# A change to a kernel

A Trainium2 kernel in raw Bass. Each change is traced through the code before it is run; then its result is given, and at the end why.

## The inputs

From the reference program:

~~~python
D_MODEL = 1024
BATCH = 1
SEQ = 256
DEPTH = 2
N_BRANCH = 4
D_BRANCH = 256
S5_GROUP = 16
S5_GROUPS = D_BRANCH // S5_GROUP
S5_STATE = 64
HEAD_DIM = 64
FOX_HEADS = D_BRANCH // HEAD_DIM
SB_HEADS = D_BRANCH // HEAD_DIM
Q_BLOCK = 128
CONV_WIDTH = 31
D_FF = 2816
N_EXPERTS = 8
TOP_K = 2
D_FF_EXPERT = 2816
N_DENSE = (DEPTH + 1) // 2
N_MOE = DEPTH // 2
EPS = 1e-6
N_S5_IN = D_BRANCH
N_FOX_QKV = 3 * D_BRANCH
N_FOX_F = FOX_HEADS
N_CONV_IN = 2 * D_BRANCH
N_SB_QKV = 3 * D_BRANCH
N_GATES = N_BRANCH * D_MODEL
D_PROJ = N_S5_IN + N_FOX_QKV + N_FOX_F + N_CONV_IN + N_SB_QKV + N_GATES
SPLIT_POINTS = [N_S5_IN,
                N_S5_IN + N_FOX_QKV,
                N_S5_IN + N_FOX_QKV + N_FOX_F,
                N_S5_IN + N_FOX_QKV + N_FOX_F + N_CONV_IN,
                N_S5_IN + N_FOX_QKV + N_FOX_F + N_CONV_IN + N_SB_QKV]
kernel_name = "hybrid_s5_fox_conformer_stickbreak_moe"
~~~

The reference program's inputs, by name, type and shape:

~~~text
x: float32 [1, 256, 1024]
g_mix: float32 [2, 1024]
w_in: float32 [2, 1024, 6404]
b_forget: float32 [2, 4]
fox_q_gain: float32 [2, 64]
fox_k_gain: float32 [2, 64]
sb_q_gain: float32 [2, 64]
sb_k_gain: float32 [2, 64]
s5_lam_re: float32 [2, 16, 64]
s5_lam_im: float32 [2, 16, 64]
s5_log_dt: float32 [2, 16]
s5_b_re: float32 [2, 16, 64, 16]
s5_b_im: float32 [2, 16, 64, 16]
s5_c_re: float32 [2, 16, 16, 64]
s5_c_im: float32 [2, 16, 16, 64]
s5_d: float32 [2, 256]
s5_w_glu: float32 [2, 256, 256]
conv_w: float32 [2, 31, 256]
conv_b: float32 [2, 256]
conv_ln_g: float32 [2, 256]
conv_ln_b: float32 [2, 256]
w_branch: float32 [2, 4, 256, 1024]
w_out: float32 [2, 1024, 1024]
g_ffn: float32 [2, 1024]
ffn_w1: float32 [1, 1024, 2816]
ffn_w3: float32 [1, 1024, 2816]
ffn_w2: float32 [1, 2816, 1024]
router_w: float32 [1, 1024, 8]
router_b: float32 [1, 8]
moe_w1: float32 [1, 8, 1024, 2816]
moe_w3: float32 [1, 8, 1024, 2816]
moe_w2: float32 [1, 8, 2816, 1024]
~~~

## The kernel

This version passes the check below. Parts that the changes do not touch are left out, as marked.

~~~python
from contextlib import ExitStack
import numpy as np
import concourse.bass as bass
from concourse import mybir
ALU = mybir.AluOpType
ACT = mybir.ActivationFunctionType
AX_X = mybir.AxisListType.X
F32 = mybir.dt.float32
F32R = mybir.dt.float32r
I32 = mybir.dt.int32
U32 = mybir.dt.uint32
P = 128
D = 1024
KT = D // P
SEQ = 256
NB = SEQ // P
DB = 256
# ... lines 18 to 22 left out
DFF = 2816
CH = 256
NCH = DFF // CH
NE = 8
# ... lines 27 to 35 left out
UNIT = 2048
# ... lines 37 to 85 left out
def build(nc, x, consts, params, router, w_in, w_branch, w_out, ffn_w1, ffn_w3, ffn_w2, moe_w1, moe_w3, moe_w2,
          out):
    with ExitStack() as ctx:
# ... lines 89 to 92 left out
        bank = [ctx.enter_context(nc.psum_tensor(f"bank{i}", [P, 512], F32)) for i in range(8)]
# ... lines 94 to 96 left out
        X = sb("X", [P, NB, D])
        H = sb("H", [P, NB, D])
# ... lines 99 to 132 left out
        route = sb("route", [P, 12, NB, NE])
# ... lines 134 to 138 left out
        with ExitStack() as mixers:
# ... lines 140 to 143 left out
            V = mixer_sb("V", [P, 2, NB, DB])
# ... lines 145 to 148 left out
        back = sb("back", [P, NB * P], F32R)
# ... lines 150 to 153 left out
        def par(l, name, a=0, b=None):
            lo_, hi_ = PARAM[name]
            return PR[:, l, lo_ + a:(hi_ if b is None else lo_ + b)]
# ... lines 157 to 166 left out
        stored = sem("stored")
# ... lines 168 to 177 left out
        turned_hi = sem("turned_hi")
        turned_lo = sem("turned_lo")
# ... lines 180 to 192 left out
        taken = sem("taken")
# ... lines 194 to 260 left out
        side_done = sem("side_done")
# ... lines 262 to 268 left out
        finished = sem("finished")
# ... lines 270 to 272 left out
        COLS = [IN_CONV, IN_CONV + DB, IN_S5] + [IN_FOX + DB * i for i in range(3)] + [IN_SB + DB * i for i in range(3)]
# ... lines 274 to 276 left out
        for l in range(2):
            src = [k_rows(w_in[l], 0, KT, c, DB) for c in COLS]
# ... lines 279 to 287 left out
            return t[:, s, :].rearrange("p (k c) -> p k c", k=nk)
        BASE = [0, MIX_UNITS + FFN_UNITS]
        DENSE0 = MIX_UNITS
# ... lines 291 to 296 stand in the diff
            eng.wait_ge(used[u.slot(j)], u.earlier(j) + 1)
        @block.sync
        def _(sp):
            for b in range(NB):
                sp.dma_start(X[:, b, :], x[0, b * P:(b + 1) * P, :]).then_inc(x_loaded[b], 16)
            sp.dma_start(C[:, 0:P + 1], consts[:, 0:P + 1]).then_inc(ident_loaded, 16)
            def load(u, j, src):
                s = u.slot(j)
                if not u.is_first(j):
                    sp.wait_ge(lo_ready[s], u.earlier(j))
                sp.dma_start(unit_view(raw, s, src.shape[1]), src).then_inc(raw_ready[s], 16)
            def load_ffn(base, steps, w1, w3, w2):
# ... lines 309 to 311 left out
                load(u, 0, w1[:, :, 0:CH])
                load(u, 1, w3[:, :, 0:CH])
                with sp.Fori(0, PAIRS) as i:
                    u = Units(base, steps + i * 2)
                    for m in range(2):
                        load(u, 2 + 3 * m, w1[:, :, bass.ds(i * (2 * CH) + (1 + m) * CH, CH)])
                        load(u, 3 + 3 * m, w3[:, :, bass.ds(i * (2 * CH) + (1 + m) * CH, CH)])
                        load(u, 4 + 3 * m, w2[:, bass.ds(i * 4 + 2 * m, 2), :])
                load(Units(base, steps), FFN_UNITS - 1, w2[:, 2 * NCH - 2:2 * NCH, :])
            def load_half(kind, half, g, src):
                if isinstance(g, int) and g == 0:
                    sp.wait_ge(lo_ready[kind], MIX_SPLITS)
                else:
                    sp.wait_ge(moe_lo[2 * kind + half], g)
                dst = raw[:, kind, half * UNIT // 2:(half + 1) * UNIT // 2]
                if kind < 2:
                    dst = dst.rearrange("p (k c) -> p k c", k=KT // 2)
                sp.dma_start(dst, src).then_inc(moe_raw[2 * kind + half], 16)
            def load_w1_w3(g, e, c0):
                for kind, w in enumerate((moe_w1, moe_w3)):
                    src = w[0, e].rearrange("(k p) n -> p k n", p=P)
                    for half in range(2):
                        load_half(kind, half, g, src[:, half * KT // 2:(half + 1) * KT // 2, bass.ds(c0, CH)])
            def load_w2(g, e, tile):
# ... lines 336 to 343 stand in the diff
                u = Units(BASE[l])
                for j, src in enumerate(mix_src[l]):
                    load(u, j, src)
                    if l == 0 and j == 0:
                        sp.dma_start(PR[:, 0, :], params[:, 0:N_PARAM]).then_inc(params_loaded[0], 16)
                    if l == 0 and j == 1:
                        sp.dma_start(C[:, P + 1:], consts[:, P + 1:]).then_inc(consts_loaded, 16)
                    if l == 0 and j == 2:
                        sp.dma_start(PR[:, 1, :], params[:, N_PARAM:]).then_inc(params_loaded[1], 16)
                        sp.dma_start(RT[:, :], router).then_inc(router_loaded, 16)
# ... lines 354 to 365 stand in the diff
                with sp.If(n_spill > t):
                    n = NE + t
                    e = sp.value_load(spill_i[0:1, 1 + t:2 + t], min_val=0, max_val=NE - 1)
# ... lines 369 to 377 stand in the diff
                s = u.slot(j)
                pool.wait_ge(hi_ready[s], u.earlier(j) + 1)
                pool.tensor_tensor(low[:, s, :], raw[:, s, :], high[:, s, :].bitcast(F32),
                                   ALU.subtract).then_inc(lo_ready[s], 1)
            step = Chain(pool, pool_step)
            def norm_root(r):
                for b in range(NB):
                    pool.wait_ge(squared, 4 * r + 2 * b + 1)
                    step(pool.tensor_scalar(stat[:, 4 + b:5 + b], stat[:, 2 * b:2 * b + 1], D * EPS, None, ALU.add))
                    pool.wait_ge(squared, 4 * r + 2 * b + 2)
                    step(pool.tensor_tensor(stat[:, 4 + b:5 + b], stat[:, 4 + b:5 + b], stat[:, 2 * b + 1:2 * b + 2], ALU.add))
                    pool.tensor_tensor(stat[:, 6 + b:7 + b], stat[:, 4 + b:5 + b], const("power"), ALU.pow).then_inc(rms_root, 1)
            pool.wait_ge(ident_loaded, 16)
            def split_rounds(a, b):
                with pool.Fori(0, b - a) as i:
# ... lines 393 to 405 left out
            def split_half(kind, half, g):
                i, cols = 2 * kind + half, slice(half * UNIT // 2, (half + 1) * UNIT // 2)
# ... lines 408 to 422 left out
            n_spill = pool.value_load(spill_i[0:1, 0:1], min_val=0, max_val=N_SPILL)
# ... lines 424 to 428 left out
        def _(act):
# ... lines 430 to 436 left out
            def split_half(kind, half, g):
                i, cols = 2 * kind + half, slice(half * UNIT // 2, (half + 1) * UNIT // 2)
# ... lines 439 to 443 left out
                act.activation(high[:, kind, cols], raw[:, kind, cols], ACT.Copy).then_inc(moe_hi[i], 1)
            def square_rows(r):
                for b in range(NB):
                    for half in range(2):
# ... lines 448 to 451 left out
                        cols = slice(half * 512, (half + 1) * 512)
                        act.activation(H[:, b, cols], X[:, b, cols], ACT.Square,
                                       accum_out=stat[:, 2 * b + half:2 * b + half + 1]).then_inc(squared, 1)
            def turn_high(t, base, gain):
                for k in range(KT):
                    if k % 2 == 0:
                        act.wait_ge(turned, 4 * t + k // 2 + 1)
                    act.activation(hT_hi[:, k, :], bank[base + k // 2][:, (k % 2) * SEQ:(k % 2 + 1) * SEQ], ACT.Copy,
                                   scale=0.5 if gain is None else gain[:, k:k + 1]).then_inc(turned_hi, 1)
            def s5_angles(l):
                a = [s5p[:, i, :] for i in range(20)]
                act.activation(a[0], par(l, "log_dt"), ACT.Exp).then_inc(s5_exp, 1)
# ... lines 464 to 468 left out
            def s5_operands(l):
                act.wait_ge(s5_turned, 2 * l + 1)
                act.activation(BT[:, :, :, :].rearrange("p a b c -> p (a b c)"), bank[6][:, :],
                               ACT.Copy).then_inc(s5_lhs, 1)
                act.wait_ge(s5_turned, 2 * l + 2)
                act.activation(CTt[:, 0, :], bank[7][:, 0:DB], ACT.Copy).then_inc(s5_lhs, 1)
                act.activation(CTt[:, 1, :], bank[7][:, DB:2 * DB], ACT.Copy, scale=-1.0).then_inc(s5_lhs, 1)
# ... lines 476 to 479 left out
            for l in range(2):
# ... lines 481 to 504 left out
                def take(i, dst, func=ACT.Copy, scale=1.0):
                    wait_products(act, mix, i)
                    act.activation(dst, halves(bank[PROJ_BANK[i]]), func, scale=scale).then_inc(taken, 1)
# ... lines 508 to 519 left out
                def gain_qk(kind):
                    for which in range(2):
                        act.wait_ge(qk_turned, 2 * (2 * l + kind) + which + 1)
                        b = bank[(6, 7, 5, 4)[2 * kind + which]]
                        g = par(l, ("fox_q", "fox_k", "sb_q", "sb_k")[2 * kind + which])
                        act.activation(qT[:, kind, which, :, :], halves(b), ACT.Copy, scale=g).then_inc(qk_gained, 1)
# ... lines 526 to 571 left out
                for u in range(MIX_UNITS):
# ... lines 573 to 580 left out
                            split_half(u + RING - MIX_UNITS, half, 0)
                    if u == 0:
                        if l:
                            act.wait_ge(ys_low, 4 * l)
# ... lines 585 to 593 stand in the diff
                        take(5, V[:, 0, :, :])
                    if u in (3, 4, 5, 6):
                        take_bu(2 * (u - 3))
# ... lines 597 to 608 stand in the diff
                    if u == 9:
                        act.wait_ge(conv_vare, l + 1)
                        act.activation(lnv[:, 1, :], lnv[:, 0, :], ACT.Sqrt).then_inc(conv_root, 1)
                        row_exp(0)
# ... lines 613 to 655 left out
                    if u == 27:
                        gates(7)
                    if u == MIX_UNITS - 5:
                        turn_high(3 * l + 1, 4, None)
# ... lines 660 to 666 stand in the diff
                        wait_products(act, u, j)
                        act.activation(silu[:, odd, :, :], halves(bank[2 * odd]), ACT.Silu).then_inc(silu_ready, 1)
                    def hidden_high(c, odd):
                        act.wait_ge(g_ready, c + 1)
                        act.activation(ys_hi[:, odd, :, :], gated_h[:, odd, :, :],
# ... lines 672 to 684 left out
                    with act.Fori(0, PAIRS) as i:
                        pair(i)
            for b in range(NB):
                act.activation(h_parts[0][:, b, :], H[:, b, :], ACT.Copy).then_inc(h_high, 1)
# ... lines 689 to 691 left out
            act.activation(route[:, 10, :, 0:1], route[:, 9, :, 0:1], ACT.Exp).then_inc(top_exp, 1)
            def gather_high(n, i, p, at=7):
# ... lines 694 to 698 left out
            def take_back(n):
                act.wait_ge(back_turned, n + 1)
                act.activation(back[:, :], bank[7][:, 0:NB * P], ACT.Copy).then_inc(side_done, 1)
            def y_high(n):
                act.wait_ge(moe_used[5], n * NCH + NCH)
                for half in range(2):
                    cols = slice(half * 512, (half + 1) * 512)
                    act.activation(y_parts[0][:, cols], bank[4 + half][:, :], ACT.Copy).then_inc(y_hi, 1)
            def hidden_high(g, odd):
                act.wait_ge(moe_turned, g + 1)
                act.activation(ys_hi[:, odd, 0, :], bank[6][:, 0:CH], ACT.Copy).then_inc(moe_g_hi, 1)
            def turn_of(n, p, carry, more):
                def step(c, odd, last=False):
                    g = n * NCH + c
                    at = c if isinstance(c, int) else None
# ... lines 714 to 719 left out
                    act.activation(silu[:, odd, 0, :], bank[2 * odd][:, 0:CH], ACT.Silu).then_inc(moe_silu, 1)
# ... lines 721 to 757 left out
            n_spill = act.value_load(spill_i[0:1, 0:1], min_val=0, max_val=N_SPILL)
# ... lines 759 to 769 left out
        def _(dve):
            step = Chain(dve, dve_step)
            tt, ts, stt = dve.tensor_tensor, dve.tensor_scalar, dve.scalar_tensor_tensor
            def scale_rows(r):
                for b in range(NB):
                    dve.wait_ge(rms_root, 2 * r + b + 1)
                    ts(H[:, b, :], X[:, b, :], stat[:, 6 + b:7 + b], float(D) ** 0.5, ALU.mult, ALU.mult).then_inc(normed, 1)
            def turn_low(t, base, gain):
                for k in range(KT):
                    dve.wait_ge(turned_hi, KT * t + k // 2 * 2 + 2)
                    stt(hT_lo[:, k, :], bank[base + k // 2][:, (k % 2) * SEQ:(k % 2 + 1) * SEQ],
                        0.5 if gain is None else gain[:, k:k + 1], hT_hi[:, k, :].bitcast(F32), ALU.mult,
                        ALU.subtract).then_inc(turned_lo, 1)
            s5a = [s5p[:, i, :] for i in range(20)]
            dt, mag, turn, arg, sin, hsin, t6, _, cos, are, aim, nre, den, kre, kim, t14, t15, t16, pc, ps = s5a
# ... lines 785 to 858 left out
            def s5_scan(l, pair):
# ... lines 860 to 884 left out
                tt(im, q[2], q[3], ALU.add).then_inc(s5_state, 1)
# ... lines 886 to 892 left out
            for l in range(2):
# ... lines 894 to 900 left out
                tt(f3, bank[4][:, 0:NB * NH].rearrange("p (b h) -> p b h", b=NB),
                   par(l, "b_forget").unsqueeze(1).to_broadcast([P, NB, NH]), ALU.add).then_inc(forget_in, 1)
# ... lines 903 to 913 left out
                step(stt(lf[:, 1, :], lf[:, 0, :], 0.0, lf[:, 3, :], ALU.min, ALU.subtract))
# ... lines 915 to 918 left out
                dve.wait_ge(taken, 13 * l + 2)
                step.mark(dve.memset(upad[:, :, 0:PAD], 0.0))
                step(stt(upad[:, :, PAD:], cs[:, :, :], 1.0, ca[:, :, :], ALU.add, ALU.mult))
                for tap in range(CONVW):
                    for c in range(CT):
                        w = par(l, "conv_w", c * CONVW + tap, c * CONVW + tap + 1)
# ... lines 925 to 927 left out
                        else:
                            step.mark(stt(ca[:, c, :], src, w, ca[:, c, :], ALU.mult, ALU.add))
                    step.settle()
                for c in range(CT):
                    ts(ca[:, c, :], ca[:, c, :], 0.5, par(l, "conv_b", c, c + 1), ALU.mult, ALU.add).then_inc(conv_sum, 1)
# ... lines 933 to 939 stand in the diff
                        ts(nrm[:, 0, which, :], nrm[:, 0, which, :], f, f * HD * EPS, ALU.mult, ALU.add).then_inc(qk_mean, 1)
                    dve.wait_ge(qk_root, 2 * l + kind + 1)
                    dve.wait_ge(qk_mean, 2 * (2 * l + kind + 1))
                    step(dve.reciprocal(nrm[:, 0, :, :], nrm[:, 1, :, :]))
                    for which in range(2):
                        v = qk[:, which, :, :].rearrange("p b (h d) -> p (b h) d", d=HD)
                        tt(v, v, nrm[:, 0, which, :].unsqueeze(2).to_broadcast([P, NB * NH, HD]),
                           ALU.mult).then_inc(qk_normed, 1)
                def ys_split(n, src, scale):
                    dve.wait_ge(ys_high, 4 * l + n + 1)
                    stt(ys_lo[:, n % 2, :, :], src, scale, ys_hi[:, n % 2, :, :].bitcast(F32), ALU.mult,
# ... lines 951 to 961 left out
                def soft(pair):
                    dve.wait_ge(z_ln, 2 * l + pair + 1)
                    for i in range(2):
                        step(stt(sc[:, i, :], bank[6 + i][:, 0:3 * P], 0.0, sc[:, i, :], ALU.max, ALU.add))
                        tt(sc[:, i, :], sc[:, i, :], const("keep"), ALU.mult).then_inc(z_soft, 1)
                def apply_gates(n, half):
                    buf = (G2, H)[n % 2]
                    for b in range(NB):
                        cols = slice(half * 512, (half + 1) * 512)
                        if half and b:
                            wait_products(dve, mix, 13 + 5 * n)
                        else:
                            dve.wait_ge(branch, 12 * l + 3 * n + 2 * half + b + 1)
                        dve.wait_ge(gate_tanh, 16 * l + 4 * n + 2 * half + b + 1)
                        if n == 0:
                            stt(M[:, b, cols], buf[:, b, cols], 1.0, bank[2 * half + b][:, :], ALU.add,
                                ALU.mult).then_inc(gated, 1)
                        else:
                            stt(buf[:, b, cols], buf[:, b, cols], 1.0, bank[2 * half + b][:, :], ALU.add,
                                ALU.mult).then_inc(gated, 1)
                            dve.wait_ge(gated, 16 * l + 4 * n + 2 * half + b + 1)
                            if n >= 2:
                                dve.wait_ge(merged, 12 * l + 4 * (n - 2) + 2 * half + b + 1)
                            tt(M[:, b, cols], M[:, b, cols], buf[:, b, cols], ALU.add).then_inc(merged, 1)
# ... lines 986 to 994 left out
                ts(lnv[:, 0, :], bank[4][:, SEQ:2 * SEQ], EPS, None, ALU.add).then_inc(conv_vare, 1)
# ... lines 996 to 1000 left out
                for c in range(CT):
                    ins = ts(ca[:, c, :], ca[:, c, :], par(l, "ln_g", c, c + 1), par(l, "ln_b", c, c + 1), ALU.mult, ALU.add)
# ... lines 1003 to 1010 left out
                stt(ca[:, :, :], cs[:, :, :], 1.0, ca[:, :, :], ALU.add, ALU.mult).then_inc(conv_out, 1)
# ... lines 1012 to 1019 left out
                apply_gates(0, 0)
                apply_gates(0, 1)
                s5_scan(l, 0)
# ... lines 1023 to 1030 stand in the diff
                s5_scan(l, 3)
                apply_gates(2, 0)
                apply_gates(2, 1)
                dve.wait_ge(s5_y, l + 1)
                y3, g3, q3 = (halves(tmp[:, i, :]) for i in (0, 1, 2))
                dve.wait_ge(s5_state, ST // 2 * (l + 1))
                for c in range(CT):
                    step.mark(stt(y3[:, c, :], uT[:, c, :], par(l, "s5_d", c, c + 1), halves(bank[4])[:, c, :],
                                  ALU.mult, ALU.add))
                step.settle()
                step(tt(q3, y3, y3, ALU.mult))
                step(ts(q3, q3, 0.044715, 1.0, ALU.mult, ALU.add))
                tt(g3, q3, y3, ALU.mult).then_inc(gelu_in, 1)
                dve.wait_ge(gelu_tanh, l + 1)
                stt(q3, cs[:, :, :], 1.0, y3, ALU.add, ALU.mult).then_inc(gelu_out, 1)
                dve.wait_ge(glu_tanh, l + 1)
                dve.wait_ge(gelu_out, l + 1)
                stt(ca[:, :, :], cs[:, :, :], 1.0, q3, ALU.add, ALU.mult).then_inc(glu_out, 1)
                ys_split(3, ca[:, :, :], 0.25)
                apply_gates(3, 0)
                apply_gates(3, 1)
                turn_low(3 * l + 1, 4, None)
                def add_to_x(r, u, base):
                    for b in range(NB):
                        for half in range(2):
                            i = 2 * b + half
                            if i < 3:
                                dve.wait_ge(last_rows, 3 * r + i + 1)
                            else:
                                wait_products(dve, u, MIX_UNITS - 1)
                            xs = X[:, b, half * 512:(half + 1) * 512]
# ... lines 1062 to 1068 stand in the diff
                        dve.wait_ge(silu_ready, c + 1)
                        tt(gated_h[:, odd, :, :], silu[:, odd, :, :], halves(bank[2 * odd + 1]), ALU.mult).then_inc(g_ready, 1)
                        dve.wait_ge(g_hi, c + 1)
                        tt(ys_lo[:, odd, :, :], gated_h[:, odd, :, :], ys_hi[:, odd, :, :].bitcast(F32),
# ... lines 1073 to 1084 left out
                    with dve.Fori(1, PAIRS) as i:
# ... lines 1086 to 1088 left out
            r = [route[:, i, :, :] for i in range(12)]
            lg, top, at, one, two, sel, comb, place, w1, gap, e, spare = r
            for b in range(NB):
                dve.wait_ge(h_high, b + 1)
                tt(h_parts[1][:, b, :], H[:, b, :], h_parts[0][:, b, :].bitcast(F32), ALU.subtract).then_inc(h_low, 1)
            dve.wait_ge(small_turned, 3)
            step(tt(lg, bank[4][:, 0:NB * NE].rearrange("p (b e) -> p b e", b=NB),
                    RT[:, KT * NE:].unsqueeze(1).to_broadcast([P, NB, NE]), ALU.add))
# ... lines 1097 to 1109 left out
            tt(sel, one, two, ALU.add).then_inc(chosen, 1)
# ... lines 1111 to 1125 left out
            for b in range(NB):
                step(ts(comb[:, b, :], one[:, b, :], w1[:, b, 0:1], None, ALU.mult))
                step(stt(comb[:, b, :], two[:, b, :], w1[:, b, 1:2], comb[:, b, :], ALU.mult, ALU.add))
            s = [spill[0:1, i, :] for i in range(4)]
            step(ts(s[0], bank[5][0:1, NB * NE:(NB + 1) * NE], float(P), None, ALU.is_gt))
            step(dve.tensor_tensor_scan(s[1], const("ones", 0, NE, rows=1), s[0], 0.0, ALU.mult, ALU.add))
            step(dve.tensor_copy(spill_i[0:1, 0:1], s[1][:, NE - 1:NE]))
            for t in range(N_SPILL):
                step(stt(s[2], s[1], float(t + 1), s[0], ALU.is_equal, ALU.mult))
                step(tt(s[2], s[2], const("iota8", rows=1), ALU.mult))
                step(dve.tensor_reduce(s[3][:, t:t + 1], s[2], AX_X, ALU.add))
            dve.tensor_copy(spill_i[0:1, 1:1 + N_SPILL], s[3][:, 0:N_SPILL]).then_inc(spill_known, 1)
            def split_half(kind, half, g):
                i, cols = 2 * kind + half, slice(half * UNIT // 2, (half + 1) * UNIT // 2)
                dve.wait_ge(moe_hi[i], g + 1)
                tt(low[:, kind, cols], raw[:, kind, cols], high[:, kind, cols].bitcast(F32),
                   ALU.subtract).then_inc(moe_lo[i], 1)
            def gather_low(n, i, p, at=7):
                dve.wait_ge(gather_hi, n * 2 + i + 1)
                for k in range(4 * i, 4 * i + 4):
                    ins = stt(hT_lo[:, k, p * P:(p + 1) * P], bank[at][:, k % 4 * P:(k % 4 + 1) * P],
                              par(1, "g_ffn", k, k + 1), hT_hi[:, k, p * P:(p + 1) * P].bitcast(F32), ALU.mult,
                              ALU.subtract)
                ins.then_inc(side_done, 1)
            def y_low(n):
                for half in range(2):
                    cols = slice(half * 512, (half + 1) * 512)
# ... lines 1153 to 1163 stand in the diff
                tt(ys_lo[:, odd, 0, :], bank[6][:, 0:CH], ys_hi[:, odd, 0, :].bitcast(F32),
                   ALU.subtract).then_inc(moe_g_lo, 1)
            def turn_of(n, p, carry, more):
                def step(c, odd, job=None, last=False):
                    g = n * NCH + c
                    at = c if isinstance(c, int) else None
                    if at == 0 and more:
                        one_hot(picks, n + 1, 7, picked)
                    if at == 0 and carry:
                        one_hot(picks_back, n - 1, 7, picked_back)
                    if at == 1 and carry:
                        y_low(n - 1)
                    if at != 0 or carry:
                        hidden_low(g - 1, 1 - odd)
# ... lines 1178 to 1182 left out
                    tt(gated_h[:, odd, 0, :], silu[:, odd, 0, :], bank[2 * odd + 1][:, 0:CH],
# ... lines 1184 to 1186 left out
                    if at in (1, 2) and more:
                        gather_low(n + 1, at - 1, 1 - p)
# ... lines 1189 to 1193 left out
                def pair(i, last=False):
                    step(i * 2 + 3, 1 - p, (lambda: add_back(n - 1, i, n - 1)) if carry else None)
                    step(i * 2 + 4, p, None, last)
                with dve.Fori(0, 4 if more else 3) as i:
# ... lines 1198 to 1200 left out
            def finish(n, p, e, where):
                g = n * NCH + NCH - 1
                one_hot(picks_back, e, where, picked_back)
# ... lines 1204 to 1210 stand in the diff
            turn_of(0, 0, False, True)
            with dve.Fori(0, NE // 2 - 1) as i:
                turn_of(i * 2 + 1, 1, True, True)
                turn_of(i * 2 + 2, 0, True, True)
            turn_of(NE - 1, 1, True, False)
            finish(NE - 1, 1, NE - 1, 7)
            n_spill = dve.value_load(spill_i[0:1, 0:1], min_val=0, max_val=N_SPILL)
            for t in range(N_SPILL):
# ... lines 1219 to 1224 stand in the diff
                    turn_of(n, p, False, False)
                    finish(n, p, e, 11)
            dve.memset(stat[:, 0:1], 0.0).then_inc(finished, 1)
        @block.tensor
        def _(pe):
            def product(dst, w, m, start, stop):
                pe.matmul(dst, w[0], m[0], start=start, stop=False, skip_group_check=True)
                pe.matmul(dst, w[1], m[0], start=False, stop=False, skip_group_check=True)
                return pe.matmul(dst, w[0], m[1], start=False, stop=stop, skip_group_check=True)
# ... lines 1234 to 1242 left out
            everything = slice(None)
            def turn(src, base, r=None, ready=None):
                def tile(k, b):
                    return pe.transpose(bank[base + k // 2][:, k % 2 * SEQ + b * P:k % 2 * SEQ + (b + 1) * P],
                                        src[:, b, k * P:(k + 1) * P], ident)
                if r is not None:
                    for b in range(NB):
                        pe.wait_ge(normed, NB * r + b + 1)
                        for k in range(KT):
                            ins = tile(k, b)
                            if b and k % 2:
                                ins.then_inc(turned, 1)
                    return
                for k in range(KT):
                    if k % (KT // 2) == 0:
                        ready(k // (KT // 2))
                    for b in range(NB):
                        ins = tile(k, b)
                    if k % 2:
                        ins.then_inc(turned, 1)
            def small_product(l, n, t):
                for k in range(KT):
                    pe.wait_ge(turned_lo, KT * t + k + 1)
                    if k == 0:
                        pe.wait_ge(small_lo, l + 1)
                    cols = slice(SMALL[l].start + k * n, SMALL[l].start + (k + 1) * n)
                    ins = product(bank[4][0:n, 0:SEQ], cut((smallw_hi, smallw_lo), everything, cols),
                                  cut(hT, everything, k, everything), k == 0, k == KT - 1)
                ins.then_inc(small_logits, 1)
            def turn_small(l, n):
                pe.wait_ge(small_rows, l + 1)
# ... lines 1274 to 1284 stand in the diff
            def token_rows(u, j, dst):
                s = arrive(u, j)
                w = parts(s, KT)
                for b in range(NB):
                    for k in range(KT):
                        ins = product(dst[:, b * DB:(b + 1) * DB], cut(hT, everything, k, slice(b * P, (b + 1) * P)),
                                      cut(w, everything, k, everything), k == 0, k == KT - 1)
                return ins, s
            def wide_rows(u, j, nk, k0, last_k, lhs, dst, events=None, free=None):
# ... lines 1294 to 1296 left out
                for half in range(n):
                    for b in range(NB):
                        if free:
                            free(half, b)
                        for k in range(nk):
                            ins = product(dst(half, b), cut(lhs, everything, k0 + k, slice(b * P, (b + 1) * P)),
                                          cut(w, everything, k, slice(half * 512, (half + 1) * 512)),
# ... lines 1304 to 1308 left out
            def last_wide_rows(u, j, k0, lhs, base, free=None):
                s = arrive(u, j)
                w = parts(s, 2)
                if free:
                    free(0, 0)
# ... lines 1314 to 1322 left out
            for l in range(2):
# ... lines 1324 to 1326 left out
                def project(u):
                    if 4 <= u < 8:
                        pe.wait_ge(taken, 13 * l + (1, 2, 3, 5)[u - 4])
                    ins, s = (channel_rows if u < 3 else token_rows)(U, u, bank[PROJ_BANK[u]])
                    ins.then_inc(used[s], 1)
                def s5_operands():
                    pe.wait_ge(s5_spread, l + 1)
                    for ri in range(2):
                        for th in range(CT):
                            ins = pe.transpose(bank[6][:, (2 * ri + th) * P:(2 * ri + th + 1) * P],
                                               s5b[:, ri, 4 * th:4 * th + 4, :, :].rearrange("p t s h -> p (t s h)"), ident)
                    ins.then_inc(s5_turned, 1)
                    for ri in range(2):
                        for th in range(CT):
                            ins = pe.transpose(bank[7][:, (2 * ri + th) * P:(2 * ri + th + 1) * P],
                                               s5c[:, ri, th, :, :].rearrange("p s n -> p (s n)"), ident)
                    ins.then_inc(s5_turned, 1)
                def bu_of(t):
                    n, jj, th = ST * l + t, t % 4, t // 4
                    if t == 0:
                        pe.wait_ge(taken, 13 * l + 3)
# ... lines 1348 to 1350 left out
                    rows = slice(32 * jj, 32 * jj + 32)
# ... lines 1352 to 1355 left out
                def turn_qk(kind, which):
                    pe.wait_ge(qk_normed, 2 * (2 * l + kind) + which + 1)
                    i = 2 * kind + which
# ... lines 1359 to 1365 stand in the diff
                    for hp in range(CT):
                        for b in range(NB):
                            ins = pe.transpose(b5[:, hp * SEQ + b * P:hp * SEQ + (b + 1) * P],
                                               qk[:, which, b, hp * P:(hp + 1) * P], ident)
                    ins.then_inc(qk_turned, 1)
                def qk_of(kind, h):
                    r0 = HD * (h % 2)
                    q, k = (qT[r0:r0 + HD, kind, which, h // 2, :] for which in range(2))
# ... lines 1374 to 1439 left out
                def conv_stat(which):
# ... lines 1441 to 1445 left out
                    for c in range(CT):
                        ins = pe.matmul(bank[4][:, which * SEQ:(which + 1) * SEQ], const("mean"),
                                        (ca if which == 0 else cs)[:, c, :], start=(c == 0), stop=(c == CT - 1),
                                        skip_group_check=True)
                    ins.then_inc((conv_mean, conv_var)[which], 1)
# ... lines 1451 to 1462 left out
                def glu():
                    pe.wait_ge(gelu_out, l + 1)
                    pe.wait_ge(a_exp, NH * l + 3)
                    w = par(l, "w_glu").rearrange("p (k c) -> p k c", k=CT)
# ... lines 1467 to 1469 left out
                            ins = pe.matmul(bank[6][:, c * SEQ:(c + 1) * SEQ], w[:, k, c * P:(c + 1) * P], g[:, k, :],
                                            start=(k == 0), stop=(k == CT - 1), skip_group_check=True)
                    ins.then_inc(glu_ready, 1)
# ... lines 1473 to 1479 stand in the diff
                            pe.wait_ge(gated, 16 * l + 4 * (n - 1) + 2 * half + b + 1)
                    ins, s = wide_rows(U, j, 4, 4 * kh, KT - 1, hT, lambda _, b: bank[2 * half + b][:, :],
                                       gate_ready if kh else None, free)
# ... lines 1483 to 1487 left out
                                       lambda half, b: pe.wait_ge(gate_tanh, 16 * l + 4 * n + 2 * half + b + 1))
                    ins.then_inc(used[s], 1)
                for u in range(9):
# ... lines 1491 to 1502 stand in the diff
                gates(0, 0, 0)
                conv_stat(1)
                fox_scores(0)
# ... lines 1506 to 1551 left out
                turn(M, 4, ready=lambda half: pe.wait_ge(merged, 12 * l + 10 + 2 * half))
                for i in range(4):
                    def free(half, b, i=i):
                        if half == 0 and b == 0:
                            pe.wait_ge(turned_lo, KT * (3 * l + 1) + 2 * i + 2)
                    if i < 3:
                        ins, s = wide_rows(U, 29 + i, 2, 2 * i, KT - 1, hT, lambda half, b: bank[2 * half + b][:, :], None, free)
# ... lines 1559 to 1569 stand in the diff
                        s = arrive(u, j)
                        w = parts(s, 2)
                        g = (ys_hi[:, odd, :, :], ys_lo[:, odd, :, :])
                        if last:
# ... lines 1574 to 1576 left out
                        for half in range(2):
                            for b in range(NB):
                                for f in range(2):
                                    ins = product(bank[4 + 2 * half + b][:, :], cut(g, everything, f, slice(b * P, (b + 1) * P)),
                                                  cut(w, everything, f, slice(half * 512, (half + 1) * 512)),
                                                  first and f == 0, last and f == 1)
# ... lines 1583 to 1586 left out
                    def pair(i, first):
                        u = Units(DENSE0, i * 2)
                        for m in range(2):
                            c, odd = i * 2 + 1 + m, 1 - m
                            if not (first and m == 0):
                                pe.wait_ge(g_ready, c - 1)
                            hidden(u, 2 + 3 * m, c, odd, 0)
                            hidden(u, 3 + 3 * m, c, odd, 1)
                            down(u, 4 + 3 * m, i * 2 + m, m, first and m == 0, False)
                    pair(0, True)
                    with pe.Fori(1, PAIRS) as i:
                        pair(i, False)
                    down(Units(DENSE0), FFN_UNITS - 1, NCH - 1, 0, False, True)
# ... lines 1600 to 1602 left out
            sel = route[:, 5, :, :]
# ... lines 1604 to 1611 left out
            def gather(n, i, free, to=7):
                pe.wait_ge(picked, n + 1)
                if free is not None:
                    pe.wait_ge(side_done, free)
                for k in range(4 * i, 4 * i + 4):
                    for b in range(NB):
                        for part in range(2):
                            ins = pe.matmul(bank[to][:, k % 4 * P:(k % 4 + 1) * P], h_parts[part][:, b, k * P:(k + 1) * P],
# ... lines 1620 to 1622 left out
            def turn_back(n, free):
                pe.wait_ge(picked_back, n + 1)
                pe.wait_ge(side_done, free)
# ... lines 1626 to 1637 stand in the diff
            def hidden(g, odd, which, p):
                w = parts(which, KT)
                for k in range(KT):
                    if k % (KT // 2) == 0:
                        half = k // (KT // 2)
                        pe.wait_ge(moe_lo[2 * which + half], g + 1)
                    ins = product(bank[2 * odd + which][:, 0:CH], cut(hT, everything, k, slice(p * P, (p + 1) * P)),
                                  cut(w, everything, k, everything), k == 0, k == KT - 1)
                    if k % (KT // 2) == KT // 2 - 1:
                        ins.then_inc(moe_used[2 * which + half], 1)
            def turn_hidden(g, odd):
                pe.wait_ge(moe_gated, g + 1)
                for f in range(2):
                    ins = pe.transpose(bank[6][:, f * P:(f + 1) * P], gated_h[:, odd, 0, f * P:(f + 1) * P], ident)
                ins.then_inc(moe_turned, 1)
            def down(g, odd, first, last):
                pe.wait_ge(moe_g_lo, g + 1)
                w = parts(2, 2)
                h = (ys_hi[:, odd, 0, :], ys_lo[:, odd, 0, :])
                for f in range(2):
                    pe.wait_ge(moe_lo[4 + f], g + 1)
                    for half in range(2):
                        ins = product(bank[4 + half][:, :], cut(h, everything, slice(f * P, (f + 1) * P)),
                                      cut(w, everything, f, slice(half * 512, (half + 1) * 512)),
                                      first and f == 0, last and f == 1)
                    ins.then_inc(moe_used[4 + f], 1)
            def turn_of(n, p, carry, more, free):
                def step(c, odd, job=None):
                    g = n * NCH + c
                    at = c if isinstance(c, int) else None
                    if at == 0:
                        pe.wait_ge(side_done, free)
                    if not (isinstance(g, int) and g < 2):
                        pe.wait_ge(moe_gated, g - 1)
                    hidden(g, odd, 0, p)
                    if at != 0 or carry:
                        turn_hidden(g - 1, 1 - odd)
                    hidden(g, odd, 1, p)
                    if at == 0 and carry:
                        turn_back(n - 1, free)
                    if at in (1, 2) and more:
                        gather(n + 1, at - 1, free + carry + at - 1)
                    if job:
                        job()
                    if at == 1 and carry:
                        pe.wait_ge(y_lo, n * 2)
                    if at != 0 or carry:
                        down(g - 1, 1 - odd, at == 1, at == 0)
                for c in range(3):
                    step(c, (p + c) % 2)
                with pe.Fori(0, 4) as i:
                    step(i * 2 + 3, 1 - p, (lambda: spread_rows(n - 1, i, free + 1 + 2 * more + i)) if carry else None)
                    step(i * 2 + 4, p)
            def finish(n, p, free):
                g = n * NCH + NCH - 1
                turn_hidden(g, p)
# ... lines 1694 to 1700 stand in the diff
            turn_of(0, 0, False, True, 2)
            with pe.Fori(0, NE // 2 - 1) as i:
                for m in range(2):
# ... lines 1704 to 1708 left out
            n_spill = pe.value_load(spill_i[0:1, 0:1], min_val=0, max_val=N_SPILL)
            for t in range(N_SPILL):
                with pe.If(n_spill > t):
# ... lines 1712 to 1716 left out
def constants():
    i = np.arange(P)
    row, col = i[:, None], i[None, :]
    t = {
        "ident": row == col, "power": np.full((P, 1), -0.5), "tri": row <= col, "tri_strict": row < col, "ones": np.ones((P, P)),
        "later": row > col, "suffix": -1.0 * (row >= col), "minus": -np.ones((P, P)), "mean": np.full((P, P), 1.0 / DB),
# ... lines 1723 to 1731 left out
def lay_out(a):
    def cols(v):
# ... lines 1734 to 1774 left out
~~~

## The check

Each version is built for the chip and then run in the instruction-level simulator with its race detector on. The run must end, and the outputs must be finite and agree with the reference within bounds. A version can fail by a data race, a semaphore race, a deadlock, NaN or inf, wrong values, a read of memory that it has not written, or a refusal by the build. The simulator fills memory that was never written with NaN and refuses most reads of bytes that still belong to an earlier tile.

## Change 1, to the kernel above

~~~diff
--- before.py
+++ after.py
@@ -291,6 +291,8 @@
         MIX_SPLITS = (2 * MIX_UNITS + FFN_UNITS) // RING
         PAIRS = (NCH - 1) // 2
         N_SPILL = 2 * SEQ // (P + 1)
+        FFN_TURN_BANK = (4, 0)
+        END_BANK = (7, 0, 1, 2)
         PROJ_BANK = (0, 1, 2, 3, 0, 1, 2, 3, 5)
         SMALL = [slice(l * KT * NH, (l + 1) * KT * NH) for l in range(2)] + [slice(2 * KT * NH, 2 * KT * NH + KT * NE)]
         def wait_products(eng, u, j):
@@ -336,8 +338,8 @@
                 src = moe_w2[0, e].rearrange("(c p) n -> p c n", p=P)
                 for half in range(2):
                     load_half(2, half, g, src[:, bass.ds(tile + half, 1), :].rearrange("p a n -> p (a n)"))
-            def load_chunks(n, e):
-                with sp.Fori(0, NCH - 1) as i:
+            def load_chunks(n, e, first=0):
+                with sp.Fori(first, NCH - 1) as i:
                     load_w1_w3(n * NCH + i + 1, e, i * CH + CH)
                     load_w2(n * NCH + i, e, i * 2)
             for l in range(2):
@@ -354,12 +356,19 @@
                 if l == 0:
                     load_ffn(DENSE0, 0, ffn_w1[0], ffn_w3[0], ffn_w2[0])
             load_w1_w3(0, 0, 0)
-            load_chunks(0, 0)
+            load_w2(0, 0, 0)
+            load_w1_w3(1, 0, CH)
+            load_chunks(0, 0, 1)
             with sp.Fori(1, NE) as e:
                 load_w1_w3(e * NCH, e, 0)
                 load_w2(e * NCH - 1, e - 1, 2 * NCH - 2)
                 load_chunks(e, e)
             load_w2(NE * NCH - 1, NE - 1, 2 * NCH - 2)
+            for i in range(4):
+                sp.wait_ge(side_done, NE * 7 - 3 + i)
+                cols = slice(i * DB, (i + 1) * DB)
+                sp.dma_start(out.rearrange("a (b p) d -> p (a b) d", p=P)[:, :, cols], X[:, :, cols]).then_inc(stored, 16)
+            sp.wait_ge(stored, 16 * 4)
             sp.wait_ge(spill_known, 1)
             n_spill = sp.value_load(spill_i[0:1, 0:1], min_val=0, max_val=N_SPILL)
             for t in range(N_SPILL):
@@ -369,9 +378,10 @@
                     load_w1_w3(n * NCH, e, 0)
                     load_chunks(n, e)
                     load_w2(n * NCH + NCH - 1, e, 2 * NCH - 2)
-            sp.wait_ge(finished, 1)
-            sp.dma_start(out.rearrange("a (b p) d -> p (a b) d", p=P), X[:, :, :]).then_inc(stored, 16)
-            sp.wait_ge(stored, 16)
+            with sp.If(n_spill > 0):
+                sp.wait_ge(finished, 1)
+                sp.dma_start(out.rearrange("a (b p) d -> p (a b) d", p=P), X[:, :, :]).then_inc(stored, 16)
+                sp.wait_ge(stored, 16 * 5)
         @block.gpsimd
         def _(pool):
             def split_low(u, j):
@@ -585,9 +595,9 @@
                         take(0, ca[:, :, :])
                     if u == 1:
                         take(1, cs[:, :, :], ACT.Tanh, 0.5)
-                        s5_operands(l)
                     if u == 2:
                         take(2, uT[:, :, :])
+                        s5_operands(l)
                     if u in (3, 4):
                         take_qk(0, u - 3)
                     if u == 5:
@@ -597,12 +607,11 @@
                         take_bu(2 * (u - 3) + 1)
                     if u == 6:
                         root_qk(0)
-                    if u == 7:
+                    if u == 8:
+                        take(8, V[:, 1, :, :])
                         gain_qk(0)
                         take_qk(1, 0)
                         take_qk(1, 1)
-                    if u == 8:
-                        take(8, V[:, 1, :, :])
                         root_qk(1)
                         act.wait_ge(conv_cent, l + 1)
                         act.activation(cs[:, :, :], ca[:, :, :], ACT.Square).then_inc(conv_sq, 1)
@@ -660,7 +669,7 @@
                 square_rows(2 * l + 1)
                 if l == 0:
                     split_high(after, 2)
-                turn_high(3 * l + 2, 0, par(l, "g_ffn"))
+                turn_high(3 * l + 2, FFN_TURN_BANK[l], par(l, "g_ffn"))
                 if l == 0:
                     s5_angles(1)
                     def hidden(u, j, odd):
@@ -933,7 +942,7 @@
                 def norm_qk(kind):
                     for which in range(2):
                         i = 3 + 3 * kind + which
-                        dve.wait_ge(taken, 13 * l + (5, 7, 10, 12)[2 * kind + which])
+                        dve.wait_ge(taken, 13 * l + (5, 7, 11, 13)[2 * kind + which])
                         step(dve.tensor_reduce(nrm[:, 0, which, :],
                                                sq[:, which, :, :].rearrange("p b (h d) -> p (b h) d", d=HD), AX_X, ALU.add))
                         f = 1.0 if which == 0 else 1.0 / HD
@@ -1023,8 +1032,8 @@
                 soft(0)
                 ys_split(1, halves(bank[5]), 1.0)
                 s5_scan(l, 1)
+                apply_gates(1, 0)
                 soft(1)
-                apply_gates(1, 0)
                 apply_gates(1, 1)
                 s5_scan(l, 2)
                 ys_split(2, halves(bank[5]), 1.0)
@@ -1062,7 +1071,7 @@
                             tt(xs, xs, bank[base + 2 * half + b][:, :], ALU.add).then_inc(x_mixed, 1)
                 add_to_x(2 * l, mix, 0)
                 scale_rows(2 * l + 1)
-                turn_low(3 * l + 2, 0, par(l, "g_ffn"))
+                turn_low(3 * l + 2, FFN_TURN_BANK[l], par(l, "g_ffn"))
                 if l == 0:
                     def hidden(u, j, c, odd):
                         wait_products(dve, u, j)
@@ -1153,11 +1162,11 @@
                     dve.wait_ge(y_hi, n * 2 + half + 1)
                     tt(y_parts[1][:, cols], bank[4 + half][:, :], y_parts[0][:, cols].bitcast(F32),
                        ALU.subtract).then_inc(y_lo, 1)
-            def add_back(n, i, e):
+            def add_back(n, i, e, at=7):
                 dve.wait_ge(spread, n * 4 + i + 1)
                 for b in range(NB):
                     xs = X[:, b, bass.ds(i * DB, DB)]
-                    ins = stt(xs, bank[7][:, b * DB:(b + 1) * DB], route[:, 6, b, bass.ds(e, 1)], xs, ALU.mult, ALU.add)
+                    ins = stt(xs, bank[at][:, b * DB:(b + 1) * DB], route[:, 6, b, bass.ds(e, 1)], xs, ALU.mult, ALU.add)
                 ins.then_inc(side_done, 1)
             def hidden_low(g, odd):
                 dve.wait_ge(moe_g_hi, g + 1)
@@ -1204,7 +1213,7 @@
                 hidden_low(g, p)
                 y_low(n)
                 for i in range(4):
-                    add_back(n, i, e)
+                    add_back(n, i, e, END_BANK[i])
             step.settle()
             for i in range(2):
                 gather_low(0, i, 0, 7 - i)
@@ -1219,6 +1228,7 @@
                 with dve.If(n_spill > t):
                     n, p = NE + t, t % 2
                     e = dve.value_load(spill_i[0:1, 1 + t:2 + t], min_val=0, max_val=NE - 1)
+                    dve.wait_ge(stored, 16 * 4)
                     one_hot(picks, e, 11, picked)
                     for i in range(2):
                         gather_low(n, i, p, 7 - i)
@@ -1274,11 +1284,13 @@
                 for b in range(NB):
                     ins = pe.transpose(bank[4][:, b * n:(b + 1) * n], lg_rows[0:n, b * P:(b + 1) * P], ident[0:n, 0:n])
                 ins.then_inc(small_turned, 1)
-            def channel_rows(u, j, dst):
+            def channel_rows(u, j, dst, fresh=None):
                 s = arrive(u, j)
                 w = parts(s, KT)
                 for c in range(2):
                     for k in range(KT):
+                        if fresh is not None and c == 0:
+                            pe.wait_ge(turned_lo, KT * fresh + k + 1)
                         ins = product(dst[:, c * SEQ:(c + 1) * SEQ], cut(w, everything, k, slice(c * P, (c + 1) * P)),
                                       cut(hT, everything, k, everything), k == 0, k == KT - 1)
                 return ins, s
@@ -1359,7 +1371,7 @@
                     if i == 0:
                         pe.wait_ge(bu_taken, ST * (l + 1))
                     if i == 2:
-                        pe.wait_ge(taken, 13 * l + 13)
+                        pe.wait_ge(taken, 13 * l + 9)
                     if i == 3:
                         pe.wait_ge(conv_vare, l + 1)
                     b5 = bank[(6, 7, 5, 4)[i]]
@@ -1473,7 +1485,7 @@
                 def gates(n, half, kh):
                     if kh == 0:
                         if n == 0:
-                            pe.wait_ge(taken, 13 * l + (8, 12)[half])
+                            pe.wait_ge(taken, 13 * l + (8, 13)[half])
                     j = 9 + 5 * n + 2 * half + kh
                     def free(_, b):
                         if kh == 0 and n:
@@ -1491,12 +1503,12 @@
                     project(u)
                     if u == 0:
                         turn_small(l, NH)
-                    if u == 1:
+                    if u == 2:
                         s5_operands()
                     if 3 <= u <= 6:
                         bu_of(2 * (u - 3))
                         bu_of(2 * (u - 3) + 1)
-                    if u == 7:
+                    if u == 8:
                         turn_qk(0, 0)
                         turn_qk(0, 1)
                         conv_stat(0)
@@ -1559,11 +1571,10 @@
                     else:
                         ins, s = last_wide_rows(U, 29 + i, 2 * i, hT, 0, free)
                     ins.then_inc(used[s], 1)
-                turn(H, 0, r=2 * l + 1)
-                pe.wait_ge(turned_lo, KT * (3 * l + 3))
+                turn(H, FFN_TURN_BANK[l], r=2 * l + 1)
                 if l == 0:
                     def hidden(u, j, c, odd, which):
-                        ins, s = channel_rows(u, j, bank[2 * odd + which])
+                        ins, s = channel_rows(u, j, bank[2 * odd + which], 2 if isinstance(c, int) and c + which == 0 else None)
                         ins.then_inc(used[s], 1)
                     def down(u, j, c, odd, first, last):
                         pe.wait_ge(g_lo, c + 1)
@@ -1626,12 +1637,12 @@
                 for b in range(NB):
                     ins = pe.transpose(bank[7][:, b * P:(b + 1) * P], picks_back[:, b, :], ident)
                 ins.then_inc(back_turned, 1)
-            def spread_rows(n, i, free):
+            def spread_rows(n, i, free, to=7):
                 pe.wait_ge(y_lo, n * 2 + 2)
                 pe.wait_ge(side_done, free)
                 for b in range(NB):
                     for part in range(2):
-                        ins = pe.matmul(bank[7][:, b * DB:(b + 1) * DB], back[:, b * P:(b + 1) * P],
+                        ins = pe.matmul(bank[to][:, b * DB:(b + 1) * DB], back[:, b * P:(b + 1) * P],
                                         y_parts[part][:, bass.ds(i * DB, DB)], start=(part == 0), stop=(part == 1),
                                         skip_group_check=True)
                 ins.then_inc(spread, 1)
@@ -1694,7 +1705,7 @@
                 turn_back(n, free)
                 down(g, p, False, True)
                 for i in range(4):
-                    spread_rows(n, i, free + 1 + i)
+                    spread_rows(n, i, free + 1, END_BANK[i])
             pe.wait_ge(h_low, NB)
             for i in range(2):
                 gather(0, i, None, 7 - i)
~~~

### Trace

**Step 1. Hunks in order.**
- Constants `FFN_TURN_BANK = (4, 0)` and `END_BANK = (7, 0, 1, 2)` are added.
- `load_chunks` gets `first`; expert 0 is primed as w1/w3 g=0, w2 g=0, w1/w3 g=1, then the loop from 1 (`raw`, `moe_raw`, `moe_lo`, `lo_ready`).
- SP stores X in four column blocks on `side_done`; the old store moves under `If(n_spill > 0)` (`stored`, `finished`).
- ACT: `s5_operands` moves from u=1 to u=2; `gain_qk(0)` and `take_qk(1, *)` move to u=8, after `take(8)`.
- ACT and DVE: the FFN turn reads `FFN_TURN_BANK[l]`.
- `norm_qk` waits become (5,7,11,13).
- DVE: `apply_gates(1, 0)` goes before `soft(1)`.
- `add_back`/`spread_rows` take a bank; `finish` uses `END_BANK`, and its spreads all wait `free + 1`.
- DVE waits `stored` 64 in the spill branch.
- `channel_rows` gets `fresh`; PE drops `turned_lo, KT * (3 * l + 3)`.
- PE: `s5_operands` moves to u=2, `turn_qk(0, *)` and `conv_stat(0)` to u=8; `taken` constants change.

**Step 2. Priming of expert 0.** Does w2 g=0 overwrite a live slot? `load_w2(0, 0, 0)` has integer g=0, so `load_half` waits `lo_ready[2]` at `MIX_SPLITS`. Gate units run 9 + 5·4 = 29 and `29 + i` adds four: 33 mixer units. `FFN_UNITS - 1` is the load after 2 + 6·5 = 32, so 33. The total is 99; with three slots, 33 splits each, the last being unit 98 on slot 2. That split feeds the product of u=32, and ACT's `split_half(u + RING - MIX_UNITS, ...)` comes afterwards, so there is no cycle. The load is now guarded directly. `load_w1_w3(1, 0, CH)` waits `moe_lo` ≥ 1. The loop's first trip, i=1, loads g=2 at column 512 and w2 g=1 at tile 2; the last, i=9, loads g=10 at 2560 and w2 g=9 at 18. Then comes w2 g=10 at tile 20 through `e * NCH - 1`. Nothing is lost or repeated.

**Step 3. The takes renumbered.** Old counts: takes 0, 1, 2 give 1..3; the two of kind 0 give 4-5 and 6-7; `take(5)` gives 8; kind 1 gives 9-10 and 11-12; `take(8)` gives 13. The bodies of `take_qk` are left out, but the old waits fix two increments each. New: `take(8)` is 9, kind 1 is 10-11 and 12-13. `norm_qk` waiting 11 and 13 fits. Banks 2 and 3 hold units 6 and 7, and `gates(0, 1, 0)` now waits 13, the last reader. Banks 0 and 1 are free at 8. `turn_qk(1, 0)` writes bank 5, read by `take(8)`, and waits 9. `project` waits (1,2,3,5) concern takes whose numbers did not move. An unseen wait on 13 for `V[:, 1]` would still cover it.

**Step 4. Can u=7 and u=8 deadlock?** PE now runs `project(7)`, `project(8)`, then `turn_qk(0, *)`. `project(8)` writes bank 5 and carries no `taken` wait. Its weights come from the ring three units back, before ACT's u=8 body. ACT at u=8 waits unit 8, then `qk_turned`. PE's turns need `qk_normed`, which needs `taken` 5 and 7 and `root_qk(0)` from u=6. Kind 1 takes follow `gain_qk(0)`, so `qk` is rewritten after both transposes. DVE's kind 1 norm gets 13 before ACT blocks in `root_qk(1)`. No cycle appears. Moving `take(8)` ahead of the gain reads bank 5 while PE may write 6 and 7: separate banks.

**Step 5. `s5_operands` at u=2.** PE's transposes into banks 6 and 7 still precede `bu_of(0)` at u=3, and ACT's copies still precede `take_bu(0)`. ACT now finishes `take(2)` before waiting `s5_turned`, and PE finishes `project(2)` before `s5_spread`; each wait has only moved later behind independent work.

**Step 6. FFN turn in banks 4-7.** For l=0, are those banks still read? `turn_low(1, 4)` read them, and the PE loop over i waited `turned_lo` 8·1 + 2·3 + 2 = 16, its last. `turn_high(2, 4)` waits `turned` 9..12; `turn_low` waits `turned_hi` 18, 20, 22, 24, so ACT has left a bank before DVE reads it. The first hidden product writes bank 0, last read by `add_to_x`; `scale_rows` follows on DVE and PE waited its `normed`. Per k it waits 17..24, t = 2, with k=7 reaching 24. The `c + which == 0` test holds only for the first hidden call; the call with which=1 comes later on PE. `down` writes banks 4-7 after 24 was seen, so both readers are gone.

**Step 7. The dropped wait for l=1.** Does PE read `hT` or rewrite banks 0-3 too early? The router call itself is left out, but the printed `small_product` waits `turned_lo, KT * t + k + 1`, reaching 48 for t=5, and `lg` uses `bank[4]`, not banks 0-3. MoE hidden products come after the routing chain. That closes on the helper's own wait.

**Step 8. `finish`.** `side_done` grows by 2 gathers, 1 take_back and 4 add_backs per expert. Before the final `turn_back` it is 16 + 7 + 28 = 51; take_back makes 52; add_backs make 53..56. Old waits `free + 1 + i` run 52..55, so free is 51. Spread 0 into bank 7 waits 52, after ACT's read. Spreads 1..3 go to banks 0, 1, 2: `turn_hidden(g, p)` waited `moe_gated` g+1, and DVE's gating read after the silu, so those banks are drained. `add_back` i reads the bank written by spread i under `spread` n·4+i+1. The X blocks from the preceding expert are complete at 52. Spreads start each 256-column group and finish it before the next `start`, so the Trainium skill's warning that `first_mm` clears a whole bank's bits harms no open group.

**Step 9. Early stores.** `NE * 7 - 3 + i` = 53..56 matches add_back i, and block i covers exactly columns i·256 to i·256+255. No other engine can supply 53 first: add_back 0 needs spread 0, which needs 52. The destination blocks are disjoint, [128, 2, 256] on both sides. SP then waits 64, all four full increments; the DMA page says only the full count means landed data, and 64 cannot come without all four.

With spill, DVE waits 64 before touching X again, after its finish had already issued increment 56, so no cycle with SP arises. The final store waits `finished`, overwrites `out` after 64, and waits 80. Without spill the early stores are the result, and `finished` has no waiter.

**Step 10. Spill and banks 0-2.** `turn_of` at 0 waits `side_done` at `free`. The call lines are left out; under the old layout the gather into bank 7 had to follow the fourth add_back, and that count includes the readers of banks 0-2.

**Step 11. `apply_gates(1, 0)` before `soft(1)`.** It waits `branch` 12l+4, 12l+5 and `gate_tanh` 16l+5, 16l+6. Its bank reads are 0 and 1 and it writes H and M; `soft(1)` uses banks 6 and 7 and `sc`, so data do not meet. `ys_split(1)` precedes both, so branch 1's operand is ready. Whether PE or ACT places something dependent on `soft(1)` before this first half stands in lines 613-655 and 1506-1551, left out. The printed lines show no such dependency.

**Step 12. Forecast.** No fault is found. The riskiest new access is the block store of X from step 9, closed by `sp.wait_ge(side_done, NE * 7 - 3 + i)` and, against later writes, `dve.wait_ge(stored, 16 * 4)`. The remaining doubt is a deadlock from the order in step 11. The version is expected to pass.

Verdict before the run: it passes the check (chance of passing: 85 in 100).

### Result

The version passed the check.

## Why change 1 passed

A near version failed with a data race:

~~~text
PsumBankConflict: PSUM bank conflict (core 0): PE WRITE(bank0) and the earlier DVE READ(bank0) both use PSUM bank 0, partitions 0-31, and nothing orders them: the earlier instruction is DVE instruction #398 and engine PE is only synchronized with DVE instructions through #397.
[cut]
~~~

From that version to this one:

~~~diff
--- before.py
+++ after.py
@@ -292,4 +292,5 @@
         PAIRS = (NCH - 1) // 2
         N_SPILL = 2 * SEQ // (P + 1)
+        FFN_TURN_BANK = (4, 0)
         END_BANK = (7, 0, 1, 2)
         PROJ_BANK = (0, 1, 2, 3, 0, 1, 2, 3, 5)
@@ -669,5 +670,5 @@
                 if l == 0:
                     split_high(after, 2)
-                turn_high(3 * l + 2, 0, par(l, "g_ffn"))
+                turn_high(3 * l + 2, FFN_TURN_BANK[l], par(l, "g_ffn"))
                 if l == 0:
                     s5_angles(1)
@@ -1071,5 +1072,5 @@
                 add_to_x(2 * l, mix, 0)
                 scale_rows(2 * l + 1)
-                turn_low(3 * l + 2, 0, par(l, "g_ffn"))
+                turn_low(3 * l + 2, FFN_TURN_BANK[l], par(l, "g_ffn"))
                 if l == 0:
                     def hidden(u, j, c, odd):
@@ -1571,5 +1572,5 @@
                         ins, s = last_wide_rows(U, 29 + i, 2 * i, hT, 0, free)
                     ins.then_inc(used[s], 1)
-                turn(H, 0, r=2 * l + 1)
+                turn(H, FFN_TURN_BANK[l], r=2 * l + 1)
                 if l == 0:
                     def hidden(u, j, c, odd, which):
~~~

The easiest place to break was the feed-forward turn of the first layer. `turn_low` reads `bank[base + k // 2]`, so each bank is read for two values of k. The first `channel_rows` waits only `KT * fresh + k + 1`, which is 17 before its k=0 product. That proves the k=0 read is done, while k=1 reads the same bank and counts 18.

In the near version the base was 0 in `turn_high`, `turn_low` and `turn(H, 0, r=2 * l + 1)`, and the first hidden product also writes bank 0. The message fits: PE writes bank 0, and is synchronized with DVE only through #397, while #398 still reads it. Likely #397 is k=0 and #398 is k=1.

`FFN_TURN_BANK = (4, 0)` keeps it right. In layer 0 the reads stay in banks 4 to 7, and `hidden` writes banks 0 to 3. `down` writes 4 to 7 only after `turned_lo` 24. The second layer keeps base 0, because `small_product` writes bank 4 under a similar per-k wait.

The rule is in the message and on the PSUM page: two engines must be ordered per bank and quadrant, not per address.

On a chip. No chip run of this version is shown, and a pass in the simulator leaves that open.

The trace in hindsight. The forecast was right. Step 6 decided it: the per-k waits run 17 to 24, the first product writes bank 0, last read by `add_to_x`, and `down` starts after 24. It did not spell out that two values of k share one bank, and step 12 ranked the X store as the riskiest access instead. Recounted, 33 units, 51 and 53 to 56 on `side_done`, and 64 and 80 on `stored` all agree.



Step 2's three slots and ACT order, step 3's two increments per `take_qk`, step 4's ring, step 7's router call and step 10's calls rested on left-out lines. The pass settles step 11's deadlock doubt for the run; whether that run took the spill branch is not shown.

To carry over. When one full wait is split into waits per k, check the PSUM bank that the consumer writes as well as the operand it reads: a bank still read for the next k needs its own ordering or a different bank.
